# A change to a kernel

A Trainium2 kernel in Tile for eight cores. Each change is traced through the code before it is run; then its result is given, and at the end why.

## The inputs

From the reference program:

~~~python
D_MODEL = 1024
BATCH = 1
SEQ = 512
DEPTH = 1
D_RNN = D_MODEL // 2
N_RNN_BLOCKS = 8
RNN_BLOCK = D_RNN // N_RNN_BLOCKS
CONV_WIDTH = 4
CONV_LEFT = 2
LRU_C = 8.0
N_ATTN_HEADS = 8
HEAD_DIM = 64
D_ATTN = N_ATTN_HEADS * HEAD_DIM
DILATED_PATTERNS = ((128, 1), (512, 4), (2048, 16))
Q_BLOCK = 128
N_BUCKETS = 32
MAX_DISTANCE = 1024
D_MIX = D_RNN + D_ATTN
D_IN = 2 * D_RNN + 3 * D_ATTN
D_FF = 4 * D_MODEL
EPS = 1e-6
NEG_INF = -1e30
kernel_name = "hybrid_rglru_dilated_attn_block"
_drawn_inputs = setup_float32
def setup_float32(seed: int = 0) -> dict:
    key = jax.random.key(0)
    ks = jax.random.split(key, 24)
    f32 = jnp.float32
    def nrm(k, shape, s):
        return jax.random.normal(k, shape, f32) * s
    def gain(k, shape):
        return 1.0 + 0.02 * jax.random.normal(k, shape, f32)
    def lam(k):
        u = jax.random.uniform(k, (DEPTH, D_RNN), f32, minval=0.9, maxval=0.999)
        s = u ** (1.0 / LRU_C)
        return jnp.log(s) - jnp.log1p(-s)
    return {
        "x": jax.random.normal(ks[0], (BATCH, SEQ, D_MODEL), f32),
        "attn_norm_g": gain(ks[1], (DEPTH, D_MODEL)),
        "w_in": nrm(ks[2], (DEPTH, D_MODEL, D_IN), D_MODEL ** -0.5),
        "conv_w": nrm(ks[3], (DEPTH, CONV_WIDTH, D_RNN), CONV_WIDTH ** -0.5),
        "conv_b": nrm(ks[4], (DEPTH, D_RNN), 0.01),
        "lru_wa_fwd": nrm(ks[5], (DEPTH, N_RNN_BLOCKS, RNN_BLOCK, RNN_BLOCK), RNN_BLOCK ** -0.5),
        "lru_ba_fwd": nrm(ks[6], (DEPTH, D_RNN), 0.01),
        "lru_wx_fwd": nrm(ks[7], (DEPTH, N_RNN_BLOCKS, RNN_BLOCK, RNN_BLOCK), RNN_BLOCK ** -0.5),
        "lru_bx_fwd": nrm(ks[8], (DEPTH, D_RNN), 0.01),
        "lru_lam_fwd": lam(ks[9]),
        "lru_wa_bwd": nrm(ks[10], (DEPTH, N_RNN_BLOCKS, RNN_BLOCK, RNN_BLOCK), RNN_BLOCK ** -0.5),
        "lru_ba_bwd": nrm(ks[11], (DEPTH, D_RNN), 0.01),
        "lru_wx_bwd": nrm(ks[12], (DEPTH, N_RNN_BLOCKS, RNN_BLOCK, RNN_BLOCK), RNN_BLOCK ** -0.5),
        "lru_bx_bwd": nrm(ks[13], (DEPTH, D_RNN), 0.01),
        "lru_lam_bwd": lam(ks[14]),
        "rel_bias": nrm(ks[15], (N_BUCKETS, N_ATTN_HEADS), 0.5),
        "norm_rnn_g": gain(ks[16], (DEPTH, D_RNN)),
        "norm_attn_g": gain(ks[17], (DEPTH, D_ATTN)),
        "w_out": nrm(ks[18], (DEPTH, D_MIX, D_MODEL), D_MIX ** -0.5),
        "mlp_norm_g": gain(ks[19], (DEPTH, D_MODEL)),
        "w_up": nrm(ks[20], (DEPTH, D_MODEL, D_FF), D_MODEL ** -0.5),
        "w_down": nrm(ks[21], (DEPTH, D_FF, D_MODEL), D_FF ** -0.5),
        "final_norm_g": gain(ks[22], (D_MODEL,)),
    }
def setup_float32(seed=0):
    import zlib
    import numpy as np
    out = dict(_drawn_inputs(seed))
    spreads = {}
    factors = {'lru_ba_fwd': 41.056,
     'lru_bx_fwd': 31.713,
     'lru_ba_bwd': 41.651,
     'lru_bx_bwd': 30.773,
     'norm_rnn_g': 74.933,
     'norm_attn_g': 79.315,
     'mlp_norm_g': 14.172,
     'final_norm_g': 22.615}
    for name, (base, spread) in spreads.items():
        noise = np.random.default_rng([zlib.crc32(name.encode()), seed]).standard_normal(out[name].shape)
        drawn = base * np.exp(spread * noise) if base else spread * noise
        out[name] = __import__('jax').numpy.asarray(drawn.astype(out[name].dtype))
    for name, factor in factors.items():
        out[name] = (out[name] * factor).astype(out[name].dtype)
    return out
def setup_inputs():
    return {k: jnp.asarray(v).astype(jnp.bfloat16) for k, v in setup_float32(0).items()}
~~~

## The kernel

This version passes the check below.

~~~python
import math
from contextlib import ExitStack
import ml_dtypes
import numpy as np
from concourse import bass, mybir
from concourse.masks import make_identity
from concourse.libnrt import (
    CoreAddress,
    get_dma_mask_from_physical,
    logical_to_physical_core_id,
)
BF = mybir.dt.bfloat16
F32 = mybir.dt.float32
A = mybir.AluOpType
AF = mybir.ActivationFunctionType
GROUPS = [list(range(8))]
SEQ = 512
EPS = 1e-6
def input_shard_spec():
    eight = ("core_a", "core_b", "hbm")
    return {
        "conv_w": (None, None, eight),
        "conv_b": (None, eight),
        "lru_wa_fwd": (None, eight, None, None),
        "lru_wx_fwd": (None, eight, None, None),
        "lru_wa_bwd": (None, eight, None, None),
        "lru_wx_bwd": (None, eight, None, None),
        "lru_ba_fwd": (None, eight),
        "lru_bx_fwd": (None, eight),
        "lru_lam_fwd": (None, eight),
        "lru_ba_bwd": (None, eight),
        "lru_bx_bwd": (None, eight),
        "lru_lam_bwd": (None, eight),
        "rel_bias": (None, eight),
        "w_up": (None, None, "core_a"),
        "w_down": (None, "core_a", None),
    }
def bucket_table():
    d = np.arange(1024, dtype=np.int64) - 511
    n = np.abs(d)
    nf = np.maximum(n, 1).astype(np.float32)
    large = 8 + (
        np.log(nf / np.float32(8)) / np.float32(math.log(1024 / 8)) * np.float32(8)
    ).astype(np.int32)
    large = np.minimum(large, 15)
    bucket = np.where(d > 0, 16, 0) + np.where(n < 8, n, large)
    table = np.zeros((35, 1024), np.float32)
    table[bucket, np.arange(1024)] = 1.0
    count = (
        (n <= 64).astype(np.int32)
        + ((n <= 256) & (d % 4 == 0)).astype(np.int32)
        + ((n <= 1024) & (d % 16 == 0)).astype(np.int32)
    )
    rest = np.where(count > 0, np.log(np.maximum(count, 1)), -1e30).astype(np.float32)
    for i in range(32, 35):
        table[i] = rest.astype(ml_dtypes.bfloat16).astype(np.float32)
        rest = np.where(count > 0, rest - table[i], 0.0).astype(np.float32)
    return (-table).astype(ml_dtypes.bfloat16)
def kernel(tc, ins, outs):
    nc = tc.nc
    E = mybir.EngineType
    with (
        tc.sbuf_pool(name="sb", bufs=1) as sb,
        tc.sbuf_pool(name="rot", bufs=2) as rot,
        tc.psum_pool(name="ps", bufs=1) as ps,
        tc.manual_schedule(engines={E.PE, E.Activation, E.DVE, E.SP}),
    ):
        body(tc, nc, ins, outs, sb, rot, ps)
def body(tc, nc, ins, outs, sb, rot, ps):
    out = outs[0]
    V, S, G, T = nc.vector, nc.scalar, nc.gpsimd, nc.tensor
    def bank(tag, shape, dtype=F32, bufs=1):
        return ps.tile(shape, dtype, tag=tag, name=tag, bufs=bufs)
    def bt(shape, dtype=F32):
        return bank("bt", shape, dtype, 2)
    def bg(shape, dtype=F32):
        return bank("bg", shape, dtype, 2)
    sync = mybir.DependencyInfo(mybir.DependencyClass.Sync, mybir.DependencyReason.DATA)
    def after(d, first):
        tc.add_manual_dep(d.ins, first.ins.name, sync, reason="order of the DMA queue")
    ident = sb.tile([128, 128], BF, name="ident")
    make_identity(nc, ident[:])
    x = sb.tile([128, 4, 1024], BF, name="x")
    xin = ins["x"][0].rearrange("(a p) d -> p a d", p=128)
    for e, a, n in ((nc.sync, 0, 1), (S, 1, 1), (S, 2, 2)):
        e.dma_start(out=x[:, a : a + n, :], in_=xin[:, a : a + n, :])
    pr = sb.tile([16, 128], BF, name="pr")
    prg = sb.tile([8, 128], BF, name="prg")
    S.dma_start(out=pr[1:5, 0:64], in_=ins["conv_w"][0])
    S.preload_act_table_set("natural_log_exp_and_others")
    relb = sb.tile([35, 1], BF, name="relb")
    V.memset(relb[32:35, :], 1.0)
    nc.sync.dma_start(out=relb[0:32, :], in_=ins["rel_bias"][:, :])
    table_d = nc.inline_tensor(bucket_table(), name="table_d")
    table = sb.tile([35, 1024], BF, name="table")
    nc.sync.dma_start(out=table[:], in_=table_d[:])
    nc.sync.dma_start(out=prg[:], in_=ins["attn_norm_g"][0].rearrange("(a b) -> a b", a=8))
    pid = nc.sync.partition_id()
    win = sb.tile([128, 8, 5, 64], BF, name="win")
    w_in = ins["w_in"][0].rearrange("(k p) (b d) -> p b k d", p=128, b=5)
    for b in range(5):
        nc.sync.dma_start(out=win[:, :, b, :], in_=w_in[:, b, :, bass.ds(pid * 64, 64)])
    G.dma_start(out=pr[0:1, 0:64], in_=ins["conv_b"][:, :])
    for h, d in enumerate(("fwd", "bwd")):
        c = slice(64 * h, 64 * h + 64)
        G.dma_start(out=pr[5:6, c], in_=ins["lru_lam_" + d][:, :])
        G.dma_start(out=pr[6:7, c], in_=ins["lru_ba_" + d][:, :])
        G.dma_start(out=pr[7:8, c], in_=ins["lru_bx_" + d][:, :])
    G.dma_start(out=pr[8:16, :], in_=ins["mlp_norm_g"][0].rearrange("(a b) -> a b", a=8))
    gw = sb.tile([128, 2, 4], BF, name="gw")
    gwf = sb.tile([128, 2, 4], F32, name="gwf")
    for h, d in enumerate(("rnn", "attn")):
        G.dma_start(out=gw[:, h], in_=ins["norm_%s_g" % d][0].rearrange("(p q) -> p q", q=4))
    onesb = sb.tile([128, 128], BF, name="onesb")
    warm = sb.tile([128, 512], BF, name="warm")
    V.memset(warm[:], 0.0)
    V.memset(onesb[:], 1.0)
    wg = sb.tile([128, 2, 128], BF, name="wg")
    V.memset(wg[:], 0.0)
    eps = sb.tile([128, 1], F32, name="eps")
    V.memset(eps[:], EPS)
    lnhalf = sb.tile([128, 1], F32, name="lnhalf")
    V.memset(lnhalf[:], math.log(0.5))
    ones2 = sb.tile([128, 1], BF, name="ones2")
    V.memset(ones2[:], 1.0 / 512)
    diag = sb.tile([128, 5, 128], BF, name="diag")
    V.memset(diag[:], 0.0)
    xr = sb.tile([128, SEQ + 4], BF, name="xr")
    V.memset(xr[:, 0:2], 0.0)
    V.memset(xr[:, SEQ + 2 : SEQ + 4], 0.0)
    got = sb.tile([128, 1024], BF, name="got")
    tail = sb.tile([128, 4, 81], F32, name="tail")
    vv = sb.tile([128, 4, 128], BF, name="vv")
    V.memset(vv[:, :, 64:128], 1.0)
    V.memset(got[:], 0.0)
    vec = sb.tile([1, 1024], F32, name="vec")
    hank = sb.tile([128, 896], F32, name="hank")
    wo = sb.tile([128, 2, 4, 1024], BF, name="wo")
    w_out = ins["w_out"][0].rearrange("(h p q) d -> h p q d", h=2, q=4)
    wup = sb.tile([128, 8, 2048], BF, name="wup")
    w_up = ins["w_up"][0].rearrange("(k p) f -> p k f", p=128)
    wdn = sb.tile([128, 16, 1024], BF, name="wdn")
    w_down = ins["w_down"][0].rearrange("(k p) f -> p k f", p=128)
    xg = sb.tile([128, 1024], BF, name="xg")
    def spread_row(name, src):
        t = sb.tile([128, 1024], BF, name=name)
        return t, nc.sync.dma_start(
            out=t[:], in_=src.rearrange("(a b) -> a b", a=1).to_broadcast([128, 1024])
        )
    def load_up(f):
        return nc.sync.dma_start(
            out=wup[:, :, 256 * f : 256 * f + 256], in_=w_up[:, :, 256 * f : 256 * f + 256]
        )
    def heat(n, tag, cols=512):
        w = bank(tag, [128, 512], F32, 2 if tag in ("bt", "bg") else 1)
        for _ in range(n):
            T.matmul(w[:, 0:cols], warm[:, 0:128], warm[:, 0:cols], start=True, stop=True)
    def heat_on(tile):
        w = bank("b3", [128, 512])
        T.matmul(w[:, 0:128], tile[:, 0:128], tile[:, 0:128], start=True, stop=True)
    heat(5, "bg")
    xt = sb.tile([128, 8, SEQ], BF, name="xt", tag="xt")
    ss = sb.tile([128, 4], F32, name="ss")
    prs = bank("b4", [128, SEQ])
    junk = sb.tile([128, 1024], BF, name="junk")
    def turn(a):
        tp = bt([128, 8, 128], BF)
        for k in range(8):
            T.transpose(tp[:, k], x[:, a, 128 * k : 128 * k + 128], ident[:])
        t = slice(128 * a, 128 * a + 128)
        (S.copy if a % 2 else V.tensor_copy)(xt[:, :, t], tp[:])
    def square(a):
        if a < 2:
            V.tensor_tensor_reduce(
                junk[:], x[:, a], x[:, a], 1.0, 0.0, op0=A.mult, op1=A.add,
                accum_out=ss[:, a : a + 1],
            )
            return
        t = slice(128 * a, 128 * a + 128)
        g = bank("b%d" % a, [128, 128])
        for k in range(8):
            T.matmul(g[:], xt[:, k, t], xt[:, k, t], start=k == 0, stop=k == 7)
        V.tensor_tensor_reduce(
            junk[:, 0:128], g[:], ident[:], 1.0, 0.0, op0=A.mult, op1=A.add,
            accum_out=ss[:, a : a + 1],
        )
    def gain(e, b):
        e.tensor_tensor(
            win[:, :, b, :], win[:, :, b, :], gin[:].unsqueeze(2).to_broadcast([128, 8, 64]), op=A.mult
        )
    for h, d in enumerate(("fwd", "bwd")):
        s = slice(64 * h, 64 * h + 64)
        nc.sync.dma_start(out=wg[s, 0, s], in_=ins["lru_wa_" + d][0, 0])
        nc.sync.dma_start(out=wg[s, 1, s], in_=ins["lru_wx_" + d][0, 0])
    nc.sync.dma_start(out=xg[:], in_=ins["x"][0][bass.ds((pid % 4) * 128, 128), :])
    nc.sync.dma_start(out=wo[:, 0], in_=w_out[0])
    square(0)
    turn(0)
    turn(1)
    square(1)
    V.tensor_copy(pr[0:5, 64:128], pr[0:5, 0:64])
    rv = sb.tile([128, 4], F32, name="rv")
    rvh = sb.tile([128, 4], BF, name="rvh")
    rvl = sb.tile([128, 4], BF, name="rvl")
    dr = sb.tile([128, 2, 4, 128], BF, name="dr")
    def factor_in(a):
        S.activation(ss[:, a], ss[:, a], AF.Ln, bias=eps[:], scale=1.0 / 1024)
        S.activation(rvh[:, a], ss[:, a], AF.Exp, scale=-0.5)
        S.activation(rv[:, a], ss[:, a], AF.Exp, scale=-0.5)
    def low(a):
        V.tensor_tensor(rvl[:, a], rv[:, a], rvh[:, a], op=A.subtract)
    def spread(a, i):
        n = a.stop - a.start
        V.tensor_tensor(
            dr[:, i, a], ident[:].unsqueeze(1).to_broadcast([128, n, 128]),
            (rvh, rvl)[i][:, a].unsqueeze(2).to_broadcast([128, n, 128]), op=A.mult,
        )
    def tap(t):
        for e, h, u in ((0, slice(0, 64), t), (64, slice(64, 128), 4 - t)):
            w = pt[h, 1 + t : 2 + t]
            if t < 2:
                V.tensor_scalar(diag[h, u, :], ident[h, :], w, None, op0=A.mult)
            else:
                S.activation(diag[h, u, :], ident[h, :], AF.Copy, scale=w)
    factor_in(slice(0, 2))
    turn(2)
    turn(3)
    prt = bank("b1", [128, 8], BF)
    T.transpose(prt[:], prg[:], ident[0:8, 0:8])
    gin = sb.tile([128, 8], BF, name="gin")
    V.tensor_copy(gin[:], prt[:])
    gain(V, 0)
    gain(G, 1)
    pvs = []
    for i in range(2):
        pvs.append(bg([1, 512]))
        T.matmul(pvs[i][:], relb[:], table[:, 512 * i : 512 * i + 512], start=True, stop=True)
    for i in range(2):
        S.copy(vec[:, 512 * i : 512 * i + 512], pvs[i][:])
    spread(slice(0, 2), 0)
    low(slice(0, 2))
    square(2)
    spread(slice(0, 2), 1)
    square(3)
    factor_in(slice(2, 4))
    prt2 = bt([128, 16], BF)
    T.transpose(prt2[:], pr[:], ident[0:16, 0:16])
    pt = sb.tile([128, 16], F32, name="pt")
    V.tensor_copy(pt[:], prt2[:])
    sp = sb.tile([128, 6], F32, name="sp")
    sp4 = sb.tile([128, 2], F32, name="sp4")
    V.tensor_scalar(sp[:, 0:1], pt[:, 5:6], -1.0, None, op0=A.mult)
    V.tensor_tensor(sp[:, 1:2], sp[:, 0:1], pt[:, 5:6], op=A.min)
    S.activation(sp[:, 2:3], sp[:, 1:2], AF.Exp)
    S.activation(sp[:, 3:4], sp[:, 2:3], AF.Ln, bias=1.0)
    tap(2)
    tap(3)
    tap(0)
    spread(slice(2, 4), 0)
    low(slice(2, 4))
    spread(slice(2, 4), 1)
    tap(1)
    V.tensor_scalar(sp[:, 4:5], sp[:, 0:1], 0.0, 4.0, op0=A.max, op1=A.mult)
    V.scalar_tensor_tensor(sp4[:, 0:1], sp[:, 3:4], 4.0, sp[:, 4:5], op0=A.mult, op1=A.add)
    hb = sb.tile([128, 2], F32, name="hb")
    V.tensor_scalar(hb[:], pt[:, 6:8], 0.5, None, op0=A.mult)
    V.tensor_scalar(sp4[:, 1:2], sp4[:, 0:1], -1.0, None, op0=A.mult)
    pa = bank("b1", [128, SEQ])
    for k in range(8):
        T.matmul(
            pa[:], win[:, k, 0:2].rearrange("p a b -> p (a b)"), xt[:, k],
            start=k == 0, stop=k == 7,
        )
        if k == 5:
            for i in range(2):
                T.matmul(
                    prs[:], onesb[:], dr[:, i].rearrange("p a t -> p (a t)"), start=i == 0, stop=i == 1
                )
    R = sb.tile([128, SEQ], F32, name="R")
    S.copy(R[:], prs[:])
    S.preload_act_table_set("gelu_apprx_tanh_and_others")
    vap = vec[:]
    nc.sync.dma_start(
        out=hank[:],
        in_=bass.AP(tensor=vap.tensor, offset=vap.offset, ap=[vap.ap[0], [1, 128], [1, 896]]),
    )
    nc.sync.dma_start(out=wo[:, 1], in_=w_out[1])
    for b in range(2, 5):
        gain(G, b)
    G.tensor_copy(gwf[:], gw[:])
    G.memset(tail[:], 0.0)
    def gain_out(q):
        return G.tensor_tensor(
            wo[:, 0, q], wo[:, 0, q], gwf[:, 0, q : q + 1].to_broadcast([128, 1024]), op=A.mult
        )
    gain_out(0)
    pb = bank("b2", [128, SEQ])
    pvv = bank("b3", [128, 4, 64])
    halves = (slice(0, 256), slice(256, 512))
    for t in (slice(0, 258), slice(258, 512)):
        o = slice(t.start + 2, t.stop + 2)
        V.tensor_tensor(xr[0:64, o], pa[0:64, t], R[0:64, t], op=A.mult)
        V.tensor_tensor(xr[64:128, o], pa[0:64, ::-1][:, t], R[0:64, ::-1][:, t], op=A.mult)
    gt = sb.tile([64, SEQ], BF, name="gt")
    V.tensor_tensor(gt[:], pa[64:128, :], R[64:128, :], op=A.mult)
    def qk(k):
        T.matmul(
            pb[:], win[:, k, 2:4].rearrange("p a b -> p (a b)"), xt[:, k], start=k == 0, stop=k == 7
        )
    for k in range(4):
        qk(k)
    pcs = [bt([128, 256]), bt([128, 256])]
    for i in range(2):
        for t in range(5):
            o = 256 * i + t
            T.matmul(pcs[i][:], diag[:, t], xr[:, o : o + 256], start=t == 0, stop=t == 4)
    xc = sb.tile([128, SEQ], BF, name="xc")
    S.activation(xc[:, halves[0]], pcs[0][:], AF.Identity, bias=pt[:, 0:1])
    gl = sb.tile([64, SEQ], BF, name="gl")
    S.activation(gl[:], gt[:], AF.Gelu_apprx_tanh)
    d = V.tensor_scalar(xc[:, halves[1]], pcs[1][:], pt[:, 0:1], None, op0=A.add)
    for f in range(5):
        after(load_up(f), d)
    pgr = bg([128, SEQ])
    pgi = bg([128, SEQ])
    thr = sb.tile([128, SEQ], F32, name="thr")
    thi = sb.tile([128, SEQ], F32, name="thi")
    for i, h in enumerate(halves):
        T.matmul(pgr[:, h], wg[:, 0], xc[:, h], start=True, stop=True)
        T.matmul(pgi[:, h], wg[:, 1], xc[:, h], start=True, stop=True)
        S.activation(thr[:, h], pgr[:, h], AF.Tanh, bias=hb[:, 0:1], scale=0.5)
        S.activation(thi[:, h], pgi[:, h], AF.Tanh, bias=hb[:, 1:2], scale=0.5)
        if i == 0:
            qk(4)
    for k in range(5, 8):
        qk(k)
    for a in range(4):
        for k in range(8):
            T.matmul(
                pvv[:, a], xt[:, k, 128 * a : 128 * a + 128], win[:, k, 4], start=k == 0, stop=k == 7
            )
    qt = sb.tile([64, SEQ], BF, name="qt")
    V.scalar_tensor_tensor(
        qt[:].rearrange("p (a t) -> p a t", a=4),
        pb[0:64].rearrange("p (a t) -> p a t", a=4)[:, :, ::-1],
        -0.125,
        R[0:64].rearrange("p (a t) -> p a t", a=4)[:, :, ::-1],
        op0=A.mult, op1=A.mult,
    )
    kt = sb.tile([64, SEQ], BF, name="kt")
    V.tensor_tensor(kt[:], pb[64:128, :], R[64:128, :], op=A.mult)
    V.tensor_tensor(vv[:, :, 0:64], pvv[:], rv[:].unsqueeze(2).to_broadcast([128, 4, 64]), op=A.mult)
    u = sb.tile([128, SEQ], F32, name="u")
    S.activation(u[:], thr[:], AF.Tanh, bias=sp4[:, 0:1], scale=sp4[:, 0:1])
    S.preload_act_table_set("natural_log_exp_and_others")
    gx = sb.tile([128, SEQ], BF, name="gx")
    G.tensor_tensor(thi[:], thi[:], xc[:], op=A.mult)
    last_gx = G.tensor_tensor(gx[:], thi[:], xc[:], op=A.add)
    aa = sb.tile([128, SEQ], F32, name="aa")
    S.activation(aa[:], thr[:], AF.Exp, bias=sp4[:, 1:2], scale=sp4[:, 1:2])
    a2 = sb.tile([128, SEQ], F32, name="a2")
    last_a2 = G.tensor_tensor(a2[:], aa[:], aa[:], op=A.mult)
    for q in range(1, 3):
        after(gain_out(q), last_a2)
    ptt = sb.tile([128, 4, SEQ], BF, name="ptt", tag="ptt")
    yr = sb.tile([64, 2, 4, 128], BF, name="yr")
    ya = sb.tile([64, 2, 4, 128], BF, name="ya")
    sc, lgs, nms, p_s, tps = {}, {}, {}, {}, {}
    def score(a, tag):
        sc[a] = bank(tag, [128, SEQ], F32, 2 if tag == "bg" else 1)
        T.matmul(sc[a][:], qt[:, 128 * a : 128 * a + 128], kt[:], start=True, stop=True)
    def bias(a):
        lgs[a] = rot.tile([128, SEQ], F32, name="lg", bufs=4)
        nms[a] = rot.tile([128, 1], F32, name="nm", bufs=4)
        o = 384 - 128 * a
        V.tensor_tensor_reduce(
            lgs[a][:], sc[a][:], hank[:, o : o + SEQ], 1.0, 3e38, op0=A.add, op1=A.min,
            accum_out=nms[a][:],
        )
    def expo(a):
        p_s[a] = rot.tile([128, SEQ], BF, name="p", bufs=4)
        S.activation(p_s[a][:], lgs[a][:], AF.Exp, bias=nms[a][:], scale=-1.0)
    def turn_p(a):
        tps[a] = bt([128, 4, 128], BF)
        for k in range(4):
            T.transpose(tps[a][:, k], p_s[a][:, 128 * k : 128 * k + 128], ident[:])
    def keep_p(a, e=V.tensor_copy):
        e(ptt[:, :, 128 * a : 128 * a + 128], tps[a][:, :, ::-1])
    py = {0: bank("b4", [128, 2, 128])}
    rc = sb.tile([64, 4, 128], F32, name="rc")
    def invert(a):
        i, g = a.start // 2, slice(a.start % 2, a.start % 2 + a.stop - a.start)
        S.activation(rc[:, a], py[i][64:128, g], AF.Ln)
        S.activation(rc[:, a], rc[:, a], AF.Exp, scale=-1.0)
    def weigh(a):
        i, g = a.start // 2, slice(a.start % 2, a.start % 2 + a.stop - a.start)
        return V.tensor_tensor(ya[:, 0, a], py[i][0:64, g], rc[:, a], op=A.mult)
    def pv(a, i):
        for k in range(4):
            T.matmul(
                py[i][:, a % 2], vv[:, k], ptt[:, k, 128 * a : 128 * a + 128],
                start=k == 0, stop=k == 3,
            )
    score(0, "b1")
    score(1, "b2")
    bias(0)
    expo(0)
    score(2, "bg")
    bias(1)
    expo(1)
    heat(1, "b3")
    bias(2)
    expo(2)
    score(3, "b1")
    heat_on(lgs[1])
    V.scalar_tensor_tensor(a2[:], a2[:], 1.0, u[:], op0=A.add, op1=A.mult)
    S.activation(a2[:], a2[:], AF.Ln)
    cf = sb.tile([128, SEQ], BF, name="cf")
    S.activation(cf[:], a2[:], AF.Exp, bias=lnhalf[:], scale=0.5)
    bias(3)
    expo(3)
    turn_p(0)
    heat(1, "b3")
    turn_p(1)
    heat(3, "b3")
    keep_p(0)
    turn_p(2)
    keep_p(1)
    pv(0, 0)
    pv(1, 0)
    bb = sb.tile([128, SEQ], F32, name="bb")
    V.tensor_tensor(bb[:], cf[:], gx[:], op=A.mult)
    hh = sb.tile([128, SEQ], BF, name="hh")
    keep_p(2, S.copy)
    heat(1, "b3")
    turn_p(3)
    V.tensor_tensor_scan(hh[:], aa[:], bb[:], 0.0, op0=A.mult, op1=A.add)
    py[1] = bank("b2", [128, 2, 128])
    pv(2, 1)
    heat(1, "b3")
    keep_p(3, S.copy)
    pv(3, 1)
    hs = sb.tile([64, SEQ], BF, name="hs")
    V.tensor_tensor(hs[:], hh[0:64, :], hh[64:128, ::-1], op=A.add)
    V.tensor_tensor(
        yr[:, 0].rearrange("p g t -> p (g t)"), hs[:], gl[:], op=A.mult
    )
    V.tensor_copy(yr[:, 1], yr[:, 0])
    invert(slice(0, 2))
    invert(slice(2, 4))
    weigh(slice(0, 2))
    S.copy(ya[:, 1, 0:2], ya[:, 0, 0:2])
    last_y = weigh(slice(2, 4))
    V.tensor_copy(ya[:, 1, 2:4], ya[:, 0, 2:4])
    for h, q in ((0, 3), (1, 0), (1, 1), (1, 2), (1, 3)):
        V.tensor_scalar(wo[:, h, q], wo[:, h, q], gwf[:, h, q : q + 1], None, op0=A.mult)
    yg = sb.tile([128, 2, 4, 128], BF, name="yg")
    fin = x
    stack = ExitStack()
    cc = stack.enter_context(
        tc.collective(
            replica_groups=GROUPS, shared_outs=[yg[:, 0], yg[:, 1], got[:], fin[:], tail[:]], sems=7
        )
    )
    sems = cc.sems
    incs = []
    for h, y in enumerate((yr, ya)):
        incs.append(
            cc.remote_dma_broadcast_einops(
                yg[:, h], y[:].rearrange("p j g t -> p (j g) t"), remote_sem=sems[6 * h],
                rearrange="R (p q) S f -> S (R p) q f", sizes=dict(q=4),
            )
        )
    for h in range(2):
        cc.wait_inc(sems[6 * h], incs[h], acquire=[yg[:, h]])
    for f in range(5, 8):
        after(load_up(f), last_y)
    for q in range(4):
        c = slice(256 * q, 256 * q + 256)
        after(nc.sync.dma_start(out=wdn[:, :, c], in_=w_down[:, :, c]), last_y)
    gb, d = spread_row("gb", ins["final_norm_g"][:])
    after(d, last_y)
    zr = [bank("b1", [128, 512]), bank("b2", [128, 512])]
    heat(5, "bg")
    ysq = sb.tile([128, 2, 4, 128], BF, name="ysq")
    rm = sb.tile([128, 2], F32, name="rm")
    for h in range(2):
        S.activation(ysq[:, h], yg[:, h], AF.Square)
    def mix(z, h, c, qs=range(4)):
        for q in qs:
            T.matmul(z[:], yg[:, h, q], wo[:, h, q, c], start=q == 0, stop=q == 3)
    def factor(h):
        pm = bank("bg", [128, 1], F32, 2)
        for q in range(4):
            T.matmul(pm[:], ysq[:, h, q], ones2[:], start=q == 0, stop=q == 3)
        S.activation(rm[:, h : h + 1], pm[:], AF.Ln, bias=eps[:])
        S.activation(rm[:, h : h + 1], rm[:, h : h + 1], AF.Exp, scale=-0.5)
    zt = sb.tile([128, 1024], F32, name="zt")
    x2b = sb.tile([128, 1024], BF, name="x2b")
    h2 = sb.tile([128, 8, 128], BF, name="h2")
    ths = {}
    def flip(q, e):
        ths[q] = bt([128, 2, 128], BF)
        for k in range(2):
            c = 256 * q + 128 * k
            T.transpose(ths[q][:, k], x2b[:, c : c + 128], ident[:])
        for k in range(2):
            g = pt[:, 8 + 2 * q + k : 9 + 2 * q + k]
            if e is S:
                S.activation(h2[:, 2 * q + k], ths[q][:, k], AF.Copy, scale=g)
            else:
                V.tensor_scalar(h2[:, 2 * q + k], ths[q][:, k], g, None, op0=A.mult)
    def half(i):
        c = slice(512 * i, 512 * i + 512)
        V.scalar_tensor_tensor(zt[:, c], zr[i][:], rm[:, 0:1], xg[:, c], op0=A.mult, op1=A.add)
    quarters = [slice(256 * q, 256 * q + 256) for q in range(4)]
    za = []
    def keep_z(q):
        c = quarters[q]
        V.scalar_tensor_tensor(
            x2b[:, c], za[q][:], rm[:, 1:2], zt[:, c], op0=A.mult, op1=A.add
        )
    def mix_a(q):
        za.append(bank(("b3", "b4", "b1", "b2")[q], [128, 256]))
        mix(za[q], 1, quarters[q])
    mix(zr[0], 0, slice(0, 512))
    factor(0)
    half(0)
    mix(zr[1], 0, slice(512, 1024), (0, 1))
    factor(1)
    mix(zr[1], 0, slice(512, 1024), (2, 3))
    half(1)
    mix_a(0)
    keep_z(0)
    mix_a(1)
    keep_z(1)
    mix_a(2)
    flip(0, S)
    keep_z(2)
    mix_a(3)
    flip(1, S)
    keep_z(3)
    flip(2, V)
    uu = sb.tile([128, 16, 128], BF, name="uu")
    pu = {}
    def up(f, js, ks):
        for j in js:
            c = 128 * (4 * f + j)
            for k in ks:
                T.matmul(pu[f][:, j], wup[:, k, c : c + 128], h2[:, k], start=k == 0, stop=k == 7)
    def act(f):
        rl = rot.tile([128, 4, 128], BF, name="rl")
        S.activation(rl[:], pu[f][:], AF.Relu)
        V.tensor_tensor(uu[:, 4 * f : 4 * f + 4], rl[:], rl[:], op=A.mult)
    pu[0] = bg([128, 4, 128])
    pu[1] = bg([128, 4, 128])
    up(0, (0,), range(4))
    flip(3, S)
    up(1, (0,), range(6))
    up(0, (0,), range(4, 8))
    up(1, (0,), (6, 7))
    up(0, range(1, 4), range(8))
    x2 = sb.tile([128, 1024], F32, name="x2")
    sq = sb.tile([128, 512], BF, name="sq")
    s2 = sb.tile([128, 2], F32, name="s2")
    s2t = sb.tile([128, 2], F32, name="s2t")
    r3 = sb.tile([128, 1], F32, name="r3")
    for i in range(2):
        c = slice(512 * i, 512 * i + 512)
        for q in (2 * i, 2 * i + 1):
            d = quarters[q]
            V.scalar_tensor_tensor(x2[:, d], za[q][:], rm[:, 1:2], zt[:, d], op0=A.mult, op1=A.add)
        S.activation(sq[:], x2[:, c], AF.Square, accum_out=s2[:, i : i + 1])
    V.tensor_reduce(s2t[:, 0:1], s2[:], axis=mybir.AxisListType.X, op=A.add)
    V.tensor_scalar(s2t[:, 1:2], s2t[:, 0:1], 1.0 / 1024, EPS, op0=A.mult, op1=A.add)
    V.reciprocal(r3[:], s2t[:, 1:2])
    act(0)
    up(1, range(1, 4), range(8))
    act(1)
    for f in range(2, 4):
        pu[f] = bg([128, 4, 128])
        up(f, range(4), range(8))
        act(f)
    give = sb.tile([128, 1024], BF, name="give")
    t3 = sb.tile([128, 1024], F32, name="t3", tag="ptt")
    x3 = sb.tile([128, 1024], F32, name="x3")
    x3g = sb.tile([128, 1024], BF, name="x3g")
    sq3 = sb.tile([128, 320], BF, name="sq3")
    s3 = sb.tile([128, 4], F32, name="s3")
    s3t = sb.tile([128, 3], F32, name="s3t")
    chunks = (slice(0, 320), slice(320, 640), slice(640, 864), slice(864, 1024))
    e = 864
    last = sb.tile([128, 81], F32, name="last")
    lc = last[:, 0:80].bitcast(BF)
    lv = last[:, 80:81]
    res = sb.tile([128, 4, 1024], BF, name="res", tag="xt")
    def route(arm, rank):
        node = arm.logical - arm.logical % 8 + rank
        phys = logical_to_physical_core_id(node, arm.node_id_4)
        core = CoreAddress.from_physical(phys)
        return dict(
            pid=core.pnc,
            routing_id=core.rid,
            dma_engine_mask=get_dma_mask_from_physical(arm.pa.phys, phys),
        )
    def engines(arm, src, dst):
        a, b = (
            logical_to_physical_core_id(arm.logical - arm.logical % 8 + r, arm.node_id_4)
            for r in (src, dst)
        )
        return bin(get_dma_mask_from_physical(a, b)).count("1")
    pd = [bank("b%d" % (1 + q), [128, c.stop - c.start]) for q, c in enumerate(chunks)]
    out_g = out[0].rearrange("(g p) d -> p g d", p=128)
    def join(q):
        c = chunks[q]
        V.scalar_tensor_tensor(x3[:, c], got[:, c], r3[:], t3[:, c], op0=A.mult, op1=A.add)
        S.activation(
            sq3[:, 0 : c.stop - c.start], x3[:, c], AF.Square, accum_out=s3[:, q : q + 1]
        )
        V.tensor_tensor(lc if q == 3 else x3g[:, c], x3[:, c], gb[:, c], op=A.mult)
    def down(q):
        c = chunks[q]
        for f in range(16):
            T.matmul(pd[q][:], uu[:, f], wdn[:, f, c], start=f == 0, stop=f == 15)
        S.copy(give[:, c], pd[q][:])
        if q == 3:
            V.scalar_tensor_tensor(t3[:, c], pd[q][:], r3[:], x2[:, c], op0=A.mult, op1=A.add)
        if q:
            join(q - 1)
        for arm in tc.SwitchCoreId([mybir.EngineType.Pool], n=128):
            me = arm.logical % 8
            if me >= 4:
                cc.remote_dma(
                    got[:, c], give[:, c], remote_sem=sems[1 + q], **route(arm, me - 4)
                )
            else:
                cc.wait_inc(sems[1 + q], engines(arm, me + 4, me), acquire=[got[:, c]])
        if q < 3:
            V.scalar_tensor_tensor(t3[:, c], pd[q][:], r3[:], x2[:, c], op0=A.mult, op1=A.add)
    def hand(dst, src):
        for arm in tc.SwitchCoreId([mybir.EngineType.Pool], n=128):
            me = arm.logical % 8
            if me in (1, 2, 3):
                cc.remote_dma(dst(me), src, remote_sem=sems[5], **route(arm, 0))
    def hand_q(q):
        c = chunks[q]
        hand(lambda me: fin[:, me, c], x3g[:, c])
    down(0)
    down(1)
    hand_q(0)
    down(2)
    hand_q(1)
    down(3)
    hand_q(2)
    V.tensor_reduce(s3t[:, 0:1], s3[:, 0:3], axis=mybir.AxisListType.X, op=A.add)
    V.tensor_scalar(s3t[:, 1:2], s3t[:, 0:1], 1.0 / 1024, EPS, op0=A.mult, op1=A.add)
    join(3)
    S.activation(s3t[:, 2:3], s3[:, 3:4], AF.Ln, bias=s3t[:, 1:2], scale=1.0 / 1024)
    S.activation(lv, s3t[:, 2:3], AF.Exp, scale=-0.5)
    hand(lambda me: tail[:, me], last[:])
    V.tensor_scalar(res[:, 0, 0:e], x3g[:, 0:e], lv, None, op0=A.mult)
    S.activation(res[:, 0, e:1024], lc, AF.Copy, scale=lv)
    for arm in tc.SwitchCoreId([mybir.EngineType.Pool], n=128):
        if arm.logical % 8 == 0:
            cc.wait_entry_barrier(synchronizes=[fin[:], tail[:]])
            cc.wait_inc(
                sems[5], 4 * sum(engines(arm, r, 0) for r in (1, 2, 3)), acquire=[fin[:], tail[:]]
            )
    stack.close()
    nc.sync.dma_start(out=out_g[:, 0], in_=res[:, 0])
    for g in (1, 2, 3):
        r = tail[:, g, 80:81]
        V.tensor_scalar(res[:, g, 0:e], fin[:, g, 0:e], r, None, op0=A.mult)
        S.activation(res[:, g, e:1024], tail[:, g, 0:80].bitcast(BF), AF.Copy, scale=r)
        nc.sync.dma_start(out=out_g[:, g], in_=res[:, g])
~~~

## The check

Each version is built for the chip and then run in the instruction-level simulator with its race detector on. The run must end, and the outputs must be finite and agree with the reference within bounds. A version can fail by a data race, a semaphore race, a deadlock, NaN or inf, wrong values, a read of memory that it has not written, or a refusal by the build. The simulator fills memory that was never written with NaN and refuses most reads of bytes that still belong to an earlier tile. Tile gives a tile its slot at its first write; tiles of one tag take their slots in the order in which the code first writes them, while other ready work may be reordered; a deadlock over slots is found when the kernel is built.

## Change 1, to the kernel above

~~~diff
--- before.py
+++ after.py
@@ -33,7 +33,8 @@
         "lru_lam_bwd": (None, eight),
         "rel_bias": (None, eight),
         "w_up": (None, None, "core_a"),
-        "w_down": (None, "core_a", None),
+        "w_down": (None, None, "core_a"),
+        "final_norm_g": ("core_a",),
     }
 def bucket_table():
     d = np.arange(1024, dtype=np.int64) - 511
@@ -96,6 +97,7 @@
     nc.sync.dma_start(out=table[:], in_=table_d[:])
     nc.sync.dma_start(out=prg[:], in_=ins["attn_norm_g"][0].rearrange("(a b) -> a b", a=8))
     pid = nc.sync.partition_id()
+    vpid = V.partition_id()
     win = sb.tile([128, 8, 5, 64], BF, name="win")
     w_in = ins["w_in"][0].rearrange("(k p) (b d) -> p b k d", p=128, b=5)
     for b in range(5):
@@ -128,24 +130,26 @@
     xr = sb.tile([128, SEQ + 4], BF, name="xr")
     V.memset(xr[:, 0:2], 0.0)
     V.memset(xr[:, SEQ + 2 : SEQ + 4], 0.0)
-    got = sb.tile([128, 1024], BF, name="got")
-    tail = sb.tile([128, 4, 81], F32, name="tail")
+    uup = sb.tile([128, 16, 128], BF, name="uup")
+    fin = sb.tile([128, 4, 2, 512], BF, name="fin")
+    tail = sb.tile([128, 8, 67], F32, name="tail")
+    G.memset(tail[:], 0.0)
+    V.memset(fin[:], 0.0)
     vv = sb.tile([128, 4, 128], BF, name="vv")
     V.memset(vv[:, :, 64:128], 1.0)
-    V.memset(got[:], 0.0)
     vec = sb.tile([1, 1024], F32, name="vec")
     hank = sb.tile([128, 896], F32, name="hank")
     wo = sb.tile([128, 2, 4, 1024], BF, name="wo")
     w_out = ins["w_out"][0].rearrange("(h p q) d -> h p q d", h=2, q=4)
     wup = sb.tile([128, 8, 2048], BF, name="wup")
     w_up = ins["w_up"][0].rearrange("(k p) f -> p k f", p=128)
-    wdn = sb.tile([128, 16, 1024], BF, name="wdn")
-    w_down = ins["w_down"][0].rearrange("(k p) f -> p k f", p=128)
+    wdn = sb.tile([128, 32, 512], BF, name="wdn")
     xg = sb.tile([128, 1024], BF, name="xg")
-    def spread_row(name, src):
-        t = sb.tile([128, 1024], BF, name=name)
-        return t, nc.sync.dma_start(
-            out=t[:], in_=src.rearrange("(a b) -> a b", a=1).to_broadcast([128, 1024])
+    def load_down(i):
+        at = (pid // 4) * 2048 + 512 * i if i < 4 else (pid // 4) * -2048 + 512 * i
+        return nc.sync.dma_start(
+            out=wdn[:, 4 * i : 4 * i + 4],
+            in_=ins["w_down"][0][bass.ds(at, 512), :].rearrange("(k p) f -> p k f", p=128),
         )
     def load_up(f):
         return nc.sync.dma_start(
@@ -192,7 +196,6 @@
         s = slice(64 * h, 64 * h + 64)
         nc.sync.dma_start(out=wg[s, 0, s], in_=ins["lru_wa_" + d][0, 0])
         nc.sync.dma_start(out=wg[s, 1, s], in_=ins["lru_wx_" + d][0, 0])
-    nc.sync.dma_start(out=xg[:], in_=ins["x"][0][bass.ds((pid % 4) * 128, 128), :])
     nc.sync.dma_start(out=wo[:, 0], in_=w_out[0])
     square(0)
     turn(0)
@@ -321,6 +324,7 @@
     d = V.tensor_scalar(xc[:, halves[1]], pcs[1][:], pt[:, 0:1], None, op0=A.add)
     for f in range(5):
         after(load_up(f), d)
+    V.tensor_copy(xg[:], x[:, bass.ds(vpid % 4, 1), :].rearrange("p a d -> p (a d)"))
     pgr = bg([128, SEQ])
     pgi = bg([128, SEQ])
     thr = sb.tile([128, SEQ], F32, name="thr")
@@ -455,11 +459,10 @@
     for h, q in ((0, 3), (1, 0), (1, 1), (1, 2), (1, 3)):
         V.tensor_scalar(wo[:, h, q], wo[:, h, q], gwf[:, h, q : q + 1], None, op0=A.mult)
     yg = sb.tile([128, 2, 4, 128], BF, name="yg")
-    fin = x
     stack = ExitStack()
     cc = stack.enter_context(
         tc.collective(
-            replica_groups=GROUPS, shared_outs=[yg[:, 0], yg[:, 1], got[:], fin[:], tail[:]], sems=7
+            replica_groups=GROUPS, shared_outs=[yg[:, 0], yg[:, 1], uup[:], fin[:], tail[:]], sems=7
         )
     )
     sems = cc.sems
@@ -475,11 +478,14 @@
         cc.wait_inc(sems[6 * h], incs[h], acquire=[yg[:, h]])
     for f in range(5, 8):
         after(load_up(f), last_y)
-    for q in range(4):
-        c = slice(256 * q, 256 * q + 256)
-        after(nc.sync.dma_start(out=wdn[:, :, c], in_=w_down[:, :, c]), last_y)
-    gb, d = spread_row("gb", ins["final_norm_g"][:])
+    gb = sb.tile([128, 512], BF, name="gb")
+    d = nc.sync.dma_start(
+        out=gb[:],
+        in_=ins["final_norm_g"][:].rearrange("(a b) -> a b", a=1).to_broadcast([128, 512]),
+    )
     after(d, last_y)
+    for i in range(6):
+        after(load_down(i), last_y)
     zr = [bank("b1", [128, 512]), bank("b2", [128, 512])]
     heat(5, "bg")
     ysq = sb.tile([128, 2, 4, 128], BF, name="ysq")
@@ -543,15 +549,46 @@
     flip(2, V)
     uu = sb.tile([128, 16, 128], BF, name="uu")
     pu = {}
+    acts = []
     def up(f, js, ks):
         for j in js:
             c = 128 * (4 * f + j)
             for k in ks:
                 T.matmul(pu[f][:, j], wup[:, k, c : c + 128], h2[:, k], start=k == 0, stop=k == 7)
+    def route(arm, rank):
+        node = arm.logical - arm.logical % 8 + rank
+        phys = logical_to_physical_core_id(node, arm.node_id_4)
+        core = CoreAddress.from_physical(phys)
+        return dict(
+            pid=core.pnc,
+            routing_id=core.rid,
+            dma_engine_mask=get_dma_mask_from_physical(arm.pa.phys, phys),
+        )
+    def engines(arm, src, dst):
+        a, b = (
+            logical_to_physical_core_id(arm.logical - arm.logical % 8 + r, arm.node_id_4)
+            for r in (src, dst)
+        )
+        return bin(get_dma_mask_from_physical(a, b)).count("1")
     def act(f):
         rl = rot.tile([128, 4, 128], BF, name="rl")
         S.activation(rl[:], pu[f][:], AF.Relu)
-        V.tensor_tensor(uu[:, 4 * f : 4 * f + 4], rl[:], rl[:], op=A.mult)
+        acts.append(V.tensor_tensor(uu[:, 4 * f : 4 * f + 4], rl[:], rl[:], op=A.mult))
+        for arm in tc.SwitchCoreId([mybir.EngineType.Pool], n=128):
+            me = arm.logical % 8
+            cc.remote_dma(
+                uup[:, 4 * f : 4 * f + 4], uu[:, 4 * f : 4 * f + 4], remote_sem=sems[1 + f],
+                **route(arm, me ^ 4),
+            )
+            if f:
+                arrive(arm, f - 1)
+            if f == 3:
+                arrive(arm, 3)
+    def arrive(arm, f):
+        me = arm.logical % 8
+        cc.wait_inc(
+            sems[1 + f], engines(arm, me ^ 4, me), acquire=[uup[:, 4 * f : 4 * f + 4]]
+        )
     pu[0] = bg([128, 4, 128])
     pu[1] = bg([128, 4, 128])
     up(0, (0,), range(4))
@@ -571,6 +608,8 @@
             d = quarters[q]
             V.scalar_tensor_tensor(x2[:, d], za[q][:], rm[:, 1:2], zt[:, d], op0=A.mult, op1=A.add)
         S.activation(sq[:], x2[:, c], AF.Square, accum_out=s2[:, i : i + 1])
+    x2o = sb.tile([128, 512], F32, name="x2o")
+    V.tensor_copy(x2o[:], x2[:, bass.ds((vpid // 4) * 512, 512)])
     V.tensor_reduce(s2t[:, 0:1], s2[:], axis=mybir.AxisListType.X, op=A.add)
     V.tensor_scalar(s2t[:, 1:2], s2t[:, 0:1], 1.0 / 1024, EPS, op0=A.mult, op1=A.add)
     V.reciprocal(r3[:], s2t[:, 1:2])
@@ -581,95 +620,60 @@
         pu[f] = bg([128, 4, 128])
         up(f, range(4), range(8))
         act(f)
-    give = sb.tile([128, 1024], BF, name="give")
-    t3 = sb.tile([128, 1024], F32, name="t3", tag="ptt")
-    x3 = sb.tile([128, 1024], F32, name="x3")
-    x3g = sb.tile([128, 1024], BF, name="x3g")
-    sq3 = sb.tile([128, 320], BF, name="sq3")
-    s3 = sb.tile([128, 4], F32, name="s3")
-    s3t = sb.tile([128, 3], F32, name="s3t")
-    chunks = (slice(0, 320), slice(320, 640), slice(640, 864), slice(864, 1024))
-    e = 864
-    last = sb.tile([128, 81], F32, name="last")
-    lc = last[:, 0:80].bitcast(BF)
-    lv = last[:, 80:81]
-    res = sb.tile([128, 4, 1024], BF, name="res", tag="xt")
-    def route(arm, rank):
-        node = arm.logical - arm.logical % 8 + rank
-        phys = logical_to_physical_core_id(node, arm.node_id_4)
-        core = CoreAddress.from_physical(phys)
-        return dict(
-            pid=core.pnc,
-            routing_id=core.rid,
-            dma_engine_mask=get_dma_mask_from_physical(arm.pa.phys, phys),
-        )
-    def engines(arm, src, dst):
-        a, b = (
-            logical_to_physical_core_id(arm.logical - arm.logical % 8 + r, arm.node_id_4)
-            for r in (src, dst)
-        )
-        return bin(get_dma_mask_from_physical(a, b)).count("1")
+    for f in (2, 3):
+        after(load_down(4 + f), acts[f])
+    x3 = sb.tile([128, 512], F32, name="x3")
+    sq3 = sb.tile([128, 192], BF, name="sq3")
+    chunks = (slice(0, 192), slice(192, 384), slice(384, 512))
     pd = [bank("b%d" % (1 + q), [128, c.stop - c.start]) for q, c in enumerate(chunks)]
-    out_g = out[0].rearrange("(g p) d -> p g d", p=128)
+    res = sb.tile([128, 4, 2, 512], BF, name="res", tag="xt")
+    tc_ = tail[:, 0, 0:64].bitcast(BF)
+    def down(q, us, k0):
+        c = chunks[q]
+        for k in range(16):
+            T.matmul(
+                pd[q][:], us[:, k], wdn[:, k0 + k, c], start=k0 + k == 0, stop=k0 + k == 31
+            )
     def join(q):
         c = chunks[q]
-        V.scalar_tensor_tensor(x3[:, c], got[:, c], r3[:], t3[:, c], op0=A.mult, op1=A.add)
+        V.scalar_tensor_tensor(x3[:, c], pd[q][:], r3[:], x2o[:, c], op0=A.mult, op1=A.add)
         S.activation(
-            sq3[:, 0 : c.stop - c.start], x3[:, c], AF.Square, accum_out=s3[:, q : q + 1]
-        )
-        V.tensor_tensor(lc if q == 3 else x3g[:, c], x3[:, c], gb[:, c], op=A.mult)
-    def down(q):
-        c = chunks[q]
-        for f in range(16):
-            T.matmul(pd[q][:], uu[:, f], wdn[:, f, c], start=f == 0, stop=f == 15)
-        S.copy(give[:, c], pd[q][:])
-        if q == 3:
-            V.scalar_tensor_tensor(t3[:, c], pd[q][:], r3[:], x2[:, c], op0=A.mult, op1=A.add)
-        if q:
-            join(q - 1)
+            sq3[:, 0 : c.stop - c.start], x3[:, c], AF.Square, accum_out=tail[:, 0, 64 + q : 65 + q]
+        )
+        V.tensor_tensor(tc_ if q == 2 else fin[:, 0, 0, c], x3[:, c], gb[:, c], op=A.mult)
         for arm in tc.SwitchCoreId([mybir.EngineType.Pool], n=128):
             me = arm.logical % 8
-            if me >= 4:
-                cc.remote_dma(
-                    got[:, c], give[:, c], remote_sem=sems[1 + q], **route(arm, me - 4)
+            if me:
+                src, dst = (
+                    (tail[:, 0], tail[:, me])
+                    if q == 2
+                    else (fin[:, 0, 0, c], fin[:, me % 4, me // 4, c])
                 )
-            else:
-                cc.wait_inc(sems[1 + q], engines(arm, me + 4, me), acquire=[got[:, c]])
-        if q < 3:
-            V.scalar_tensor_tensor(t3[:, c], pd[q][:], r3[:], x2[:, c], op0=A.mult, op1=A.add)
-    def hand(dst, src):
-        for arm in tc.SwitchCoreId([mybir.EngineType.Pool], n=128):
-            me = arm.logical % 8
-            if me in (1, 2, 3):
-                cc.remote_dma(dst(me), src, remote_sem=sems[5], **route(arm, 0))
-    def hand_q(q):
-        c = chunks[q]
-        hand(lambda me: fin[:, me, c], x3g[:, c])
-    down(0)
-    down(1)
-    hand_q(0)
-    down(2)
-    hand_q(1)
-    down(3)
-    hand_q(2)
-    V.tensor_reduce(s3t[:, 0:1], s3[:, 0:3], axis=mybir.AxisListType.X, op=A.add)
-    V.tensor_scalar(s3t[:, 1:2], s3t[:, 0:1], 1.0 / 1024, EPS, op0=A.mult, op1=A.add)
-    join(3)
-    S.activation(s3t[:, 2:3], s3[:, 3:4], AF.Ln, bias=s3t[:, 1:2], scale=1.0 / 1024)
-    S.activation(lv, s3t[:, 2:3], AF.Exp, scale=-0.5)
-    hand(lambda me: tail[:, me], last[:])
-    V.tensor_scalar(res[:, 0, 0:e], x3g[:, 0:e], lv, None, op0=A.mult)
-    S.activation(res[:, 0, e:1024], lc, AF.Copy, scale=lv)
+                cc.remote_dma(dst, src, remote_sem=sems[5], **route(arm, 0))
+    for q in range(3):
+        down(q, uu, 0)
+    for q in range(3):
+        down(q, uup, 16)
+        join(q)
     for arm in tc.SwitchCoreId([mybir.EngineType.Pool], n=128):
         if arm.logical % 8 == 0:
             cc.wait_entry_barrier(synchronizes=[fin[:], tail[:]])
             cc.wait_inc(
-                sems[5], 4 * sum(engines(arm, r, 0) for r in (1, 2, 3)), acquire=[fin[:], tail[:]]
+                sems[5], 3 * sum(engines(arm, r, 0) for r in range(1, 8)),
+                acquire=[fin[:], tail[:]],
             )
     stack.close()
-    nc.sync.dma_start(out=out_g[:, 0], in_=res[:, 0])
-    for g in (1, 2, 3):
-        r = tail[:, g, 80:81]
-        V.tensor_scalar(res[:, g, 0:e], fin[:, g, 0:e], r, None, op0=A.mult)
-        S.activation(res[:, g, e:1024], tail[:, g, 0:80].bitcast(BF), AF.Copy, scale=r)
-        nc.sync.dma_start(out=out_g[:, g], in_=res[:, g])
+    r4 = sb.tile([128, 4], F32, name="r4")
+    V.tensor_reduce(
+        r4[:], tail[:, :, 64:67].rearrange("p (h g) q -> p g h q", h=2),
+        axis=mybir.AxisListType.XY, op=A.add,
+    )
+    S.activation(r4[:], r4[:], AF.Ln, bias=eps[:], scale=1.0 / 1024)
+    S.activation(r4[:], r4[:], AF.Exp, scale=-0.5)
+    ends = tail[:, :, 0:64].bitcast(BF).rearrange("p (h g) d -> p g h d", h=2)
+    out_g = out[0].rearrange("(g p) d -> p g d", p=128)
+    for g in range(4):
+        r = r4[:, g : g + 1]
+        V.tensor_scalar(res[:, g, :, 0:384], fin[:, g, :, 0:384], r, None, op0=A.mult)
+        S.activation(res[:, g, :, 384:512], ends[:, g], AF.Copy, scale=r)
+        nc.sync.dma_start(out=out_g[:, g], in_=res[:, g].rearrange("p h d -> p (h d)"))
~~~

### Trace

1. The diff in order.
- Spec: `w_down` becomes `(None, None, "core_a")`, so 4096 rows by 512 columns per core; `final_norm_g` becomes 512 long.
- `vpid` is a partition id on DVE.
- `got` goes. `uup` [128,16,128] BF, `fin` [128,4,2,512] BF (no longer `fin = x`) and `tail` [128,8,67] F32 come; `tail` and `fin` are memset.
- `wdn` becomes [128,32,512]; `load_down(i)` loads 512 rows.
- `xg` is copied from `x` by DVE instead of loaded by DMA.
- `shared_outs` takes `uup`; `gb` shrinks to 512 columns; six `load_down` calls follow `last_y`.
- `act(f)` sends `uu` to `me ^ 4` on `sems[1 + f]`; `arrive` waits.
- `x2o` holds half of `x2`.
- `give`, `t3`, `x3g`, `s3`, `s3t`, `last` go; `x3`, `sq3` shrink; `pd` uses b1 to b3; `res` keeps tag xt; `r4` is new; `sems[5]` now expects three sends from each of seven cores.

2. Are the new row offsets right? In `(pid // 4) * 2048 + 512 * i`, core 0 reads rows 0, 512, 1024, 1536 for i=0..3, and core 4 reads 2048 to 3584. In `(pid // 4) * -2048 + 512 * i`, core 0 at i=4 reads 2048 and at i=7 reads 3584; core 4 reads 0 and 1536. Block i covers `wdn[:, 4*i : 4*i+4]`, so slots 0-15 hold the core's own half of the FF rows and 16-31 the other half. `down(q, uu, 0)` and `down(q, uup, 16)` match that. The greatest end is 3584+512=4096. This closes in bounds.

3. Do the halves of columns match? `w_down` and `gb` carry the columns of `core_a`. `x2o` takes `(vpid // 4) * 512`, the same half if `core_a` is `pid // 4`, which the old pairing of `me` with `me - 4` over the split FF rows also needed. Core 5 sends to `fin[:, 1, 1, c]`: token group 1, column half 1. `tail[:, 5]` under `(h g)` with g=4 is h=1, g=1. The values agree.

4. Semaphores of the exchange. f=0: send on sems[1]. f=1: send on sems[2], wait sems[1]. f=2: send on sems[3], wait sems[2]. f=3: send on sems[4], wait sems[3], then sems[4]. Each core sends f before it waits for f-1, and the partner does the same, so no cycle of waits arises. Each semaphore has one sender and one round, counted by `engines(arm, me ^ 4, me)`. Indices 0 and 6 belong to `yg`, and `sems=7` covers all. No other increment can meet these waits.

5. `sems[5]`: each of ranks 1 to 7 sends at q=0, 1 and 2. Core 0 waits for `3 * sum(engines(arm, r, 0) for r in range(1, 8))`, once, for all of them. The old count was four sends from three ranks. The count agrees.

6. Does a local write meet a remote one in `fin` or `tail`? Locally every core writes `fin[:, 0, 0, c]` and `tail[:, 0]`. Remote writes on core 0 go to me=1..7; index (0,0) belongs to me=0, which sends nothing. The memsets of both tiles precede the collective, and core 0 keeps `wait_entry_barrier(synchronizes=[fin[:], tail[:]])`. `uup` has no memset, but all 16 slots are written by four sends of four slots and read after `acquire`. Disjoint regions close this.

7. PSUM: `pd` are [128,192], [128,192] and [128,128] F32 in b1, b2, b3. `down(q, uu, 0)` leaves three groups open, but in three banks, so a start does not clear another group's bits; the Trainium skill's page on PSUM states clearing over one bank and its quadrants. `start` holds only at k0+k=0 and `stop` only at 31. The earlier `za` readers precede in DVE order: the `x2` writes. Closed.

8. Operands: `tc_` is 64 F32 words as 128 BF, and chunk 2 is 512-384=128 wide. `accum_out` writes tail columns 64 to 66. `xg` reads `x[:, bass.ds(vpid % 4, 1), :]` from a tile wholly loaded before; `fin` no longer overwrites it. DVE and Activation operands are in SBUF or PSUM. All written before read.

9. Does the space hold? Dropping `fin = x` costs 8192 bytes. The sb pool has one slot per tag, so per-partition bytes add up. Tiles kept:
- ident 256, x 8192, pr 256, prg 256, table 2048, win 5120: 16128.
- onesb 256, warm 1024, wg 512, diag 1280, xr 1032, vv 1024: 5128, total 21256.
- vec 4096, hank 3584: 28936.
- wo 16384, wup 32768, wdn 32·512·2=32768: 110856.
- xg 2048, xt (also res) 8192: 121096.
- junk, dr, R at 2048: 127240. gt, xc, gl at 1024: 130312.
- thr, thi 4096; qt, kt 2048: 136456.
- u, aa, a2 6144; gx 1024: 143624.
- ptt 4096; yr, ya, rc 6144: 153864.
- cf, hh, hs 3072; bb 2048: 158984.
- yg, ysq 4096; zt 4096; x2b, h2 4096: 171272.
- uu 4096, x2 4096, sq 1024: 180488.
- rot: lg 4·2048, p 4·1024, rl 2·1024: 14336, total 194824.

Tiles with fewer partitions still reserve their bytes on all, so vec counts in full.

10. Remaining tiles. Before: got 2048, tail 1296, gb 2048, give 2048, x3 4096, x3g 2048, sq3 640, last 324 make 14548 (t3 sat in ptt), so 209372. Small tiles padded to 32 bytes (relb, gw, gwf, eps, ss, rv, pt, sp, hb, rm, four nm and the like) add about 800 to 900: about 210300. After: uup 4096, fin 8192, tail 2144, gb 1024, x2o 2048, x3 2048, sq3 384 make 19936, so 214760, and about 215600 with the small ones.

11. The limit: the Trainium skill's page on SBUF gives 224 KiB active less 16 KiB of DMA-descriptor scratch, about 208 KiB. The old kernel fits by about 2,500 bytes; the new one exceeds it by about 1,900 bytes even before the small tiles are counted. Could one slot be shared? `res` with tag xt is already counted in xt; `t3`, the other sharer, is gone; `uup`, `fin`, `x2o` and `x3` all carry their own names and no tag. Nothing printed shares them. The old `fin = x` and `tag="ptt"` would be needless under 224 KiB, which fits a limit near 208 KiB.

12. Weighing. Routing, counts, banks and values close. The space total exceeds the stated usable size on every schedule, and the build meets this before any run. The doubt left is that the page says "about 208 KiB" and the excess is near 2.7 KB; if the builder reserved less scratch, the kernel would likely pass. The forecast is a refusal for lack of SBUF.

Verdict before the run: the build refuses it (chance of passing: 30 in 100).

### Result

The version was refused by the build.

~~~text
ValueError: Not enough space for pool "rot" with 14.125 kb per partition, max_allocated=0 in MemoryType.SB. There was 11.4375 kb per partition left
Pool allocated at kernel.py:77
~~~

## Trying a fix

Step 11 found this fault. Pool "rot" asks 14.125 kb, which is 14464 bytes with nm padded; 11.4375 kb, or 11712, are left: 2752 short. The repair must free that much. One tag puts 4096-byte x2 into the slot of dead ptt, which t3 had shared.

~~~diff
--- before.py
+++ after.py
@@ -598,5 +598,5 @@
     up(1, (0,), (6, 7))
     up(0, range(1, 4), range(8))
-    x2 = sb.tile([128, 1024], F32, name="x2")
+    x2 = sb.tile([128, 1024], F32, name="x2", tag="ptt")
     sq = sb.tile([128, 512], BF, name="sq")
     s2 = sb.tile([128, 2], F32, name="s2")
~~~

Both tiles take 4096 bytes per partition, so the sum falls by 4096 and 1344 bytes remain. The last read of ptt is pv(3, 1), before the first write of x2, and no later line reads ptt, so no deadlock over the slot arises. The risk is a fault that the refusal hid: the negative factor in load_down, the index from vpid, or uup, which has no local write. Steps 2 to 8 speak against one. Chance of passing: 72 in 100.

The patched version passed the check.

The run confirms that 4096 freed bytes are enough, that the tag `ptt` brings no deadlock over its slot, and that the exchange passes in the simulator; the patched version was not run on a chip. The patch cures the fault for the check and keeps the whole change. No overlap is lost: `x2` already depends on `pv(3, 1)` through `ya`, `yg` and `za`. `zt`, also 4096 bytes, could have taken the slot instead.

## Why change 1 failed

Every name or tag of a pool with `bufs=1` keeps one slot, unless its tiles pass a `bufs` of their own, and all slots of "sb" and "rot" must fit together in the roughly 208 KiB that the Trainium skill's page on SBUF gives as usable. Before the change shared slots, among them `fin = x` and `t3` in `ptt`, kept the kernel inside. The change gives `fin` its own 8192 bytes and, by the sums of step 10, adds 5388 bytes net to a kernel that had about 2,500 free. The loss of `t3` adds nothing by itself, for `t3` is gone; it leaves the slot of `ptt` without a second user.

On a chip. The build refuses this version, so no program exists and nothing reaches a chip.

The trace in hindsight. Steps 9 to 11 decided it: their total, with the small tiles, puts the excess within about 150 bytes of the true one.

Step 4 gives a wrong reason: "Each core sends f before it waits for f-1, and the partner does the same, so no cycle of waits arises." Here `cc.wait_inc` without `block_collective=True` executes nothing and holds no engine by itself; later uses of the `acquire` buffers wait. Its conclusion stands.

Step 12 left the scratch reserve as a doubt; the result settles the usable size near 208 KiB. The exchange over `sems[1]` to `sems[5]`, never reached in the failing version, ran in the patched version and passed.

To carry over. When a change adds or enlarges tiles, or replaces an alias such as `fin = x` or a shared tag by tiles of their own, add up every slot of all SBUF pools that are open at the same time, per partition, padding included, against about 208 KiB, and look for dead tiles whose tags the new ones could share.
